# A change to a kernel

A Trainium2 kernel in Tile for eight cores. Each change is traced through the code before it is run; then its result is given, and at the end why.

## The inputs

From the reference program:

~~~python
D_MODEL = 2048
BATCH = 1
SEQ = 256
DEPTH = 2
POOL_WIDTH = D_MODEL // 2
POOL_WINDOWS = (2, 4, 8, 16)
POOL_GROUP = POOL_WIDTH // len(POOL_WINDOWS)
HEAD_DIM = 128
N_HEADS = (D_MODEL - POOL_WIDTH) // HEAD_DIM
N_KV = 2
GROUP_SIZE = N_HEADS // N_KV
ATT_WIDTH = N_HEADS * HEAD_DIM
KV_WIDTH = N_KV * HEAD_DIM
CMP_LEN = 32
CMP_STRIDE = 16
SLC_LEN = 64
SLC_TOPK = 16
WIN = 512
Q_BLOCK = 128
SLC_Q_CHUNK = 32
D_FF = -(-8 * D_MODEL // (3 * 256)) * 256
IN_COLS = POOL_WIDTH + ATT_WIDTH + 6 * KV_WIDTH + 3 * N_HEADS
NORM_EPS = 1e-6
NEG_INF = -1e30
FORCE_BONUS = 1e3
kernel_name = "hymba_pool_nsa_alibi_adaln_block"
_drawn_inputs = setup_float32
def setup_float32(seed: int = 0) -> dict:
    key = jax.random.key(0)
    ks = jax.random.split(key, 17)
    f32 = jnp.float32
    nrm = lambda k, shape, s: jax.random.normal(k, shape, f32) * s
    L = DEPTH
    return {
        "x": nrm(ks[0], (BATCH, SEQ, D_MODEL), 1.0),
        "c": nrm(ks[1], (BATCH, D_MODEL), 1.0),
        "w_ada": nrm(ks[2], (L, D_MODEL, 6 * D_MODEL), 0.5 * D_MODEL ** -0.5),
        "b_ada": nrm(ks[3], (L, 6 * D_MODEL), 0.02),
        "norm_g": 1.0 + nrm(ks[4], (L, 2, D_MODEL), 0.05),
        "w_in": nrm(ks[5], (L, D_MODEL, IN_COLS), D_MODEL ** -0.5),
        "q_gain": 1.0 + nrm(ks[6], (L, HEAD_DIM), 0.05),
        "k_gain": 1.0 + nrm(ks[7], (L, 3, HEAD_DIM), 0.05),
        "pe_cmp": nrm(ks[8], (L, 2, CMP_LEN, HEAD_DIM), 0.5),
        "w_cmp1": nrm(ks[9], (L, 2, CMP_LEN * HEAD_DIM, HEAD_DIM), (CMP_LEN * HEAD_DIM) ** -0.5),
        "w_cmp2": nrm(ks[10], (L, 2, HEAD_DIM, HEAD_DIM), HEAD_DIM ** -0.5),
        "w_pool": nrm(ks[11], (L, len(POOL_WINDOWS), POOL_GROUP, POOL_GROUP), POOL_GROUP ** -0.5),
        "pool_scale": 1.0 + nrm(ks[12], (L, POOL_WIDTH), 0.05),
        "w_out": nrm(ks[13], (L, D_MODEL, D_MODEL), D_MODEL ** -0.5),
        "w_gate_up": nrm(ks[14], (L, D_MODEL, 2 * D_FF), D_MODEL ** -0.5),
        "w_down": nrm(ks[15], (L, D_FF, D_MODEL), D_FF ** -0.5),
    }
def setup_float32(seed=0):
    import zlib
    import numpy as np
    out = dict(_drawn_inputs(seed))
    spreads = {}
    factors = {'q_gain': 8.0, 'k_gain': 8.0, 'pool_scale': 4.175}
    for name, (base, spread) in spreads.items():
        noise = np.random.default_rng([zlib.crc32(name.encode()), seed]).standard_normal(out[name].shape)
        drawn = base * np.exp(spread * noise) if base else spread * noise
        out[name] = __import__('jax').numpy.asarray(drawn.astype(out[name].dtype))
    for name, factor in factors.items():
        out[name] = (out[name] * factor).astype(out[name].dtype)
    return out
def setup_inputs():
    return {k: jnp.asarray(v).astype(jnp.bfloat16) for k, v in setup_float32(0).items()}
~~~

## The kernel

This version passes the check below.

~~~python
import numpy as np
import ml_dtypes
import concourse.bass as bass
from concourse import mybir
ALL = ("core_a", "core_b", "hbm")
AF = mybir.ActivationFunctionType
OP = mybir.AluOpType
AX = mybir.AxisListType
BF = mybir.dt.bfloat16
F32 = mybir.dt.float32
GROUPS = [list(range(8))]
T, D, L = 256, 2048, 2
FF = 704
EPS = 1e-6
NEG = -1e30
BLOCKS = [[0], [1]]
WINDOW_BYTES = 850_000
ORDER = """
O:r0A0,r0B0,kvA0,kvB0,rcA0,rcB0,r1A0,r1B0,yrA0,yrB0 00 01 mA- mB- i0 kA0 kB0 kA0 p0 qA0 kA0 qA0 kB0 kB0 kA0 qA0 qB0
kB0 uA0 qB0 uA0 aA0 qB0 uB0 aA0 aB0 aA0 uA0 uB0 aA0 aB0 uA0 uB0 02 aA0 aB0 uB0 03 aA0 aB0 04 aB0 aB0 oA0 oB0 nA0 nB0
gA0 gA0 gA0 gA0 gA0 gA0 gB0 gA0 gB0 gA0 gB0 gA0 gB0 gA0 gB0 gA0 gB0 gA0 gB0 gB0 dA0 gB0 gB0 dA0 gB0 dA0 gB0 dA0 dA0 05
dB0 dB0 dB0 sA0 dB0 dB0 LD O:r0A1,r0B1,kvA1,kvB1,rcA1,rcB1,r1A1,r1B1,yrA1 10 11 i1 p1 mA0 sB0 12 mB0 13 kA1 qA1 kB1
kA1 kA1 qA1 kB1 kB1 kA1 qA1 qB1 kB1 uA1 qB1 uA1 aA1 qB1 uB1 aA1 aB1 aA1 uA1 uB1 aA1 aB1 uA1 uB1 14 aA1 aB1 uB1 aA1 aB1
15 aB1 aB1 oA1 nA1 oB1 gA1 nB1 gA1 gA1 gA1 gA1 gB1 gA1 gB1 gA1 gB1 gA1 gB1 gA1 gB1 gA1 gB1 gA1 gB1 gA1 gB1 gB1 dA1 gB1
dA1 gB1 gB1 dA1 dA1 dB1 dA1 O:yrB1,frA1,frB1 dB1 dB1 dB1 sA1 dB1 fA1 sB1 fB1
"""
def input_shard_spec():
    return {
        "x": (None, None, ALL),
        "norm_g": (None, None, ALL),
        "w_out": (None, None, ALL),
        "w_down": (None, ALL, None),
        "w_pool": (None, ("core_a", "core_b"), None, "hbm"),
        "pool_scale": (None, ALL),
        "w_cmp1": (None, "core_b", None, None),
        "pe_cmp": (None, "core_b", None, None),
    }
def _tables():
    t = np.arange(T)
    alibi = np.zeros((8, 128, 2, 272), np.float32)
    end = np.arange(15) * 16 + 31
    for h in range(8):
        s = 2.0 ** -(h + 1)
        b = np.where(t[:, None] >= t[None, :], -s * (t[:, None] - t[None, :]), NEG)
        e = np.where(t[:, None] >= end[None, :], -s * (t[:, None] - end[None, :]), NEG)
        full = np.concatenate([b, e, np.zeros((T, 1))], 1)
        alibi[h] = full.reshape(2, 128, 272).transpose(1, 0, 2)
    pool = np.zeros((4, 128, 3, 128), np.float32)
    for gi, w in enumerate((2, 4, 8, 16)):
        lo = np.maximum(t + 1 - w, 0)
        cnt = (t + 1 - lo).astype(np.float32)
        a = ((t[:, None] >= lo[None, :]) & (t[:, None] <= t[None, :])) / cnt[None, :]
        a = a - np.eye(T)
        pool[gi, :, 0] = a[:128, :128]
        pool[gi, :, 1] = a[:128, 128:]
        pool[gi, :, 2] = a[128:, 128:]
    cols = np.zeros((8, 128, 16), np.float32)
    for c in range(8):
        r = c % 4
        isk = r in (0, 2)
        cols[c, :, 0] = -0.5 if isk else 0.0
        cols[c, :, 1] = 1.0 if r == 0 else 0.0
        cols[c, :, 2] = 1.0 if r == 2 else 0.0
        cols[c, :, 3] = 0.0 if isk else 1.0
        cols[c, :, 4] = (np.arange(128) >= 31).astype(np.float32)
        cols[c, :, 5] = 1.0
        cols[c, :, 6] = -0.5
        cols[c, :, 7] = -0.5
        for i in range(3):
            cols[c, 64 + 3 * c + i, 8 + i] = 1.0
    return alibi.astype(ml_dtypes.bfloat16), pool.astype(ml_dtypes.bfloat16), cols
def kernel(tc, ins, outs):
    nc = tc.nc
    out = outs[0]
    alibi_np, pool_np, cols_np = _tables()
    alibi_d = nc.inline_tensor(alibi_np, name="alibi_tab")
    pool_d = nc.inline_tensor(pool_np, name="pool_tab")
    cols_d = nc.inline_tensor(cols_np, name="cols_tab")
    ident_d = nc.inline_tensor(np.eye(128, dtype=np.float32), name="ident_tab")
    identb_d = nc.inline_tensor(np.eye(128, dtype=ml_dtypes.bfloat16), name="identb_tab")
    SYNC = mybir.DependencyInfo(mybir.DependencyClass.Sync, mybir.DependencyReason.DATA)
    stream = []
    def wdma(out_ap, in_ap, cost=1.0):
        d = nc.sync.dma_start(out=out_ap, in_=in_ap)
        n = 2 * cost
        for e in out_ap.shape:
            n *= e
        after = 0
        for prev, pn in reversed(stream):
            if after + n > WINDOW_BYTES:
                tc.add_manual_dep(d.ins, prev.ins.name, SYNC, reason="weight stream window")
                break
            after += pn
        stream.append((d, n))
        return d
    pid = nc.sync.partition_id()
    rr = pid % 4
    gg = pid // 4
    vpid = nc.vector.partition_id()
    cst = tc.sbuf_pool(name="cst", bufs=1)
    wp = tc.sbuf_pool(name="wp", bufs=1)
    ap_ = tc.sbuf_pool(name="act", bufs=1)
    ps_acc = tc.psum_pool(name="ps_acc", bufs=4)
    ps_sm = tc.psum_pool(name="ps_sm", bufs=4)
    with cst as cst, wp as wp, ap_ as act, ps_acc as ps_acc, ps_sm as ps_sm:
        def acc(shape, dt=F32):
            return ps_acc.tile(shape, dt, name="acc", tag="acc")
        def small(shape, dt=F32):
            return ps_sm.tile(shape, dt, name="smps", tag="smps")
        vr = cst.tile([58, 128], BF, name="vr")
        cols = cst.tile([128, 16], F32, name="cols")
        xa = cst.tile([128, 2, 256], BF, name="xa")
        identb = cst.tile([128, 128], BF, name="identb")
        ident = cst.tile([128, 128], F32, name="ident")
        nc.scalar.dma_start(out=vr[0:16, :], in_=ins["c"].rearrange("o (k p) -> (o k) p", p=128))
        nc.scalar.dma_start(out=identb[:], in_=identb_d[:, :])
        nc.scalar.dma_start(out=xa[:], in_=ins["x"][0].rearrange("(t p) f -> p t f", p=128))
        nc.scalar.dma_start(out=ident[:], in_=ident_d[:, :])
        nc.scalar.dma_start(out=vr[40:48, :], in_=ins["norm_g"].rearrange("l i (f p) -> (l i f) p", p=128))
        nc.scalar.dma_start(out=vr[48:50, :], in_=ins["q_gain"][:, :])
        nc.scalar.dma_start(out=vr[50:56, :], in_=ins["k_gain"].rearrange("l i p -> (l i) p"))
        nc.scalar.dma_start(out=vr[56:58, :], in_=ins["pool_scale"][:, :])
        def pid_loads():
            for l in range(L):
                nc.sync.dma_start(
                    out=vr[16 + 12 * l : 28 + 12 * l, :],
                    in_=ins["b_ada"][l : l + 1, :].rearrange("o (j c e) -> (o j) c e", j=6, c=8)[:, bass.ds(pid, 1), :].rearrange(
                        "j c (f p) -> j (c f) p", p=128
                    ),
                )
            nc.sync.dma_start(out=cols[:], in_=cols_d[bass.ds(pid, 1)].rearrange("o p n -> p (o n)"))
        ones = cst.tile([128, 1], BF, name="ones")
        nc.vector.memset(ones[:], 1.0)
        W = [dict() for _ in range(L)]
        def load_ada(l, j):
            t = wp.tile([128, 16, 256], BF, name=f"ada{j}", tag=f"ada{j % 3}")
            src = ins["w_ada"][l, :, bass.ds(pid * 256 + j * 2048, 256)].rearrange("(k p) n -> p k n", p=128)
            for k0, k1 in ((0, 6), (6, 11), (11, 16)):
                wdma(t[:, k0:k1], src[:, k0:k1])
            W[l]["ada", j] = t
        def col(l, o, n):
            return ins["w_in"][l][:, bass.ds(o, n)].rearrange("(k p) n -> p k n", p=128)
        def load_kv(l):
            hg = wp.tile([128, 16, 88], BF, name="w_hg")
            wdma(hg[:, :, 0:64], col(l, (rr // 2) * 256 + gg * 128 + (rr % 2) * 64 + 2048, 64), 2.0)
            wdma(hg[:, :, 64:88], ins["w_in"][l][:, 3584:3608].rearrange("(k p) n -> p k n", p=128), 2.0)
            mn = wp.tile([128, 16, 128], BF, name="w_mn")
            for h in (0, 8):
                wdma(mn[:, h : h + 8], col(l, rr * 256 + gg * 128 + 2560, 128)[:, h : h + 8], 2.0)
            c1 = wp.tile([64, 32, 128], BF, name="w_c1")
            c1s = ins["w_cmp1"][l, 0].rearrange("(l h d) n -> h d l n", l=32, h=2)[bass.ds(rr % 2, 1)].rearrange("h d l n -> d (h l) n")
            if l == 0:
                wdma(pe_raw[0:32, :], pe_src(0))
                wdma(pe_raw[32:64, :], pe_src(1))
            for h in (0, 16):
                wdma(c1[:, h : h + 16], c1s[:, h : h + 16], 2.0)
            W[l].update(hg=hg, mn=mn, c1=c1)
        def load_qu(l):
            wq = wp.tile([128, 16, 128], BF, name="w_q")
            for h in (0, 8):
                wdma(wq[:, h : h + 8], col(l, pid * 128 + 1024, 128)[:, h : h + 8], 2.0)
            c2 = wp.tile([128, 2, 128], BF, name="w_c2")
            wdma(c2[:], ins["w_cmp2"][l].rearrange("i p n -> p i n"))
            if l == 0:
                wdma(alibi[:], alibi_d[bass.ds(pid, 1)].rearrange("o p t n -> p (o t) n"))
                wdma(ptab[:], pool_d[bass.ds(pid // 2, 1)].rearrange("o p t n -> p (o t) n"))
            wu = wp.tile([128, 16, 256], BF, name="w_u")
            wdma(wu[:, 0:8], col(l, (pid // 2) * 256, 256)[:, 0:8])
            wdma(wu[:, 8:16], col(l, (pid // 2) * 256, 256)[:, 8:16])
            wpl = wp.tile([128, 2, 128], BF, name="w_pl")
            wdma(wpl[:], ins["w_pool"][l, 0].rearrange("(k p) n -> p k n", p=128))
            W[l].update(q=wq, u=wu, c2=c2, pl=wpl)
        def load_out(l):
            wo = wp.tile([128, 16, 256], BF, name="w_o")
            src = ins["w_out"][l].rearrange("(k p) n -> p k n", p=128)
            wdma(wo[:, 0:8], src[:, 0:8])
            wdma(wo[:, 8:16], src[:, 8:16])
            W[l]["o"] = wo
        def load_gu(l):
            ts = {}
            for c0, cn, cw in ((0, 256, 256), (256, 448, 512)):
                for h in range(2):
                    t = wp.tile([128, 8, 2, cw], BF, name=f"w_gu{c0}_{h}")
                    for k in range(0, 8, 2):
                        kk = h * 8 + k
                        s = ins["w_gate_up"][l, kk * 128 : (kk + 2) * 128, :].rearrange("(k p) (s c n) -> p k s c n", p=128, s=2, c=8)
                        for q in range(2):
                            wdma(t[:, k : k + 2, q, 0:cn], s[:, :, q, bass.ds(pid, 1), c0 : c0 + cn].rearrange("p k c n -> p k (c n)"))
                    ts[c0, h] = t
            W[l]["gu"] = ts
        def load_down(l):
            ts = []
            last = wp.tile([128, 2048], BF, name="w_dl")
            (nc.gpsimd if l == 0 else nc.vector).memset(last[64:128, :], 0.0)
            wdma(last[0:64, :], ins["w_down"][l, 640:704, :])
            for q in range(4):
                t = wp.tile([128, 5, 512], BF, name=f"w_d{q}")
                src = ins["w_down"][l, 0:640, q * 512 : q * 512 + 512].rearrange("(k p) n -> p k n", p=128)
                wdma(t[:, 0:3], src[:, 0:3])
                wdma(t[:, 3:5], src[:, 3:5])
                ts.append(t)
            W[l]["d"] = (ts, last)
        AT = []
        for b, blk in enumerate(BLOCKS):
            AT.append(cst.tile([128, 6, 128 * len(blk)], BF, name=f"A{b}"))
            nc.gpsimd.memset(AT[b][64:128, 5, :], 0.0)
        for l in range(L):
            load_ada(l, 0)
            if l == 0:
                pid_loads()
            load_ada(l, 1)
            if l == 0:
                pe_raw = cst.tile([64, 64], BF, name="pe_raw")
                def pe_src(i):
                    return ins["pe_cmp"][i, 0].rearrange("l (h d) -> l h d", h=2)[:, bass.ds(rr % 2, 1), :].rearrange("l h d -> l (h d)")
                alibi = cst.tile([128, 2, 272], BF, name="alibi")
                ptab = cst.tile([128, 3, 128], BF, name="ptab")
            load_kv(l)
            load_qu(l)
            load_ada(l, 2)
            load_out(l)
            load_ada(l, 3)
            load_ada(l, 4)
            load_gu(l)
            if l == 0:
                load_down(l)
            load_ada(l, 5)
        vps = small([128, 58], BF)
        nc.tensor.transpose(vps[:], vr[:], identb[0:58, 0:58])
        vc = cst.tile([128, 58], F32, name="vc")
        nc.vector.tensor_copy(vc[:], vps[:])
        th = cst.tile([128, 16], F32, name="cth")
        nc.scalar.activation(th[:], vc[:, 0:16], AF.Tanh, scale=0.5)
        cs = cst.tile([128, 16], F32, name="cs")
        nc.vector.scalar_tensor_tensor(out=cs[:], in0=th[:], scalar=1.0, in1=vc[:, 0:16], op0=OP.add, op1=OP.mult)
        cond = cst.tile([128, 16], BF, name="cond")
        nc.vector.tensor_scalar(out=cond[:], in0=cs[:], scalar1=0.5, scalar2=None, op0=OP.mult)
        qg = cst.tile([128, 2], F32, name="qg")
        nc.vector.tensor_scalar(out=qg[:], in0=vc[:, 48:50], scalar1=128.0**-0.5, scalar2=None, op0=OP.mult)
        mg = cst.tile([128, 2], F32, name="mg")
        for l in range(L):
            k = 50 + 3 * l
            nc.vector.tensor_scalar(out=mg[:, l : l + 1], in0=vc[:, k + 1 : k + 2], scalar1=cols[:, 1:2], scalar2=cols[:, 3:4], op0=OP.mult, op1=OP.add)
            nc.vector.scalar_tensor_tensor(
                out=mg[:, l : l + 1], in0=vc[:, k + 2 : k + 3], scalar=cols[:, 2:3], in1=mg[:, l : l + 1], op0=OP.mult, op1=OP.add
            )
        peT = cst.tile([64, 64], BF, name="peT")
        xps = small([128, 2, 256], BF)
        for tt in range(2):
            for ft in range(2):
                nc.tensor.transpose(xps[:, ft, tt * 128 : tt * 128 + 128], xa[:, tt, ft * 128 : ft * 128 + 128], identb[:])
        X = []
        for b, blk in enumerate(BLOCKS):
            n = 128 * len(blk)
            xt = act.tile([128, 2, n], F32, name=f"x{b}_0")
            nc.vector.tensor_copy(xt[:], xps[:, :, blk[0] * 128 : blk[0] * 128 + n])
            X.append(xt)
        MOD = [dict() for _ in range(L)]
        def ada(l, j):
            w = W[l]["ada", j]
            p = small([128, 2])
            for ft in range(2):
                for k in range(16):
                    nc.tensor.matmul(p[:, ft : ft + 1], lhsT=w[:, k, ft * 128 : ft * 128 + 128], rhs=cond[:, k : k + 1], start=k == 0, stop=k == 15)
            m = cst.tile([128, 2], F32, name=f"mod{l}_{j}")
            c0 = 16 + 12 * l + 2 * j
            nc.vector.tensor_tensor(out=m[:], in0=p[:], in1=vc[:, c0 : c0 + 2], op=OP.add)
            if j in (1, 4):
                g0 = 40 + 4 * l + (0 if j == 1 else 2)
                nc.vector.scalar_tensor_tensor(out=m[:], in0=m[:], scalar=1.0, in1=vc[:, g0 : g0 + 2], op0=OP.add, op1=OP.mult)
            if j == 5:
                nc.vector.tensor_scalar(out=m[:], in0=m[:], scalar1=0.5, scalar2=None, op0=OP.mult)
            MOD[l][j] = m
        SHAPE = dict(
            r0=("rcv0", lambda n: 2 * (n + 1) + n // 64),
            r1=("rcv1", lambda n: 2 * (n + 1) + n // 64),
            kv=("rkv", lambda n: n + 32),
            rc=("b8", lambda n: 2 * n),
            yr=("yr", lambda n: 2 * n),
            fr=("rcv0", lambda n: 2 * n),
        )
        BLK = {}
        def open_block(*keys):
            close_block()
            dst = []
            for nm, b in keys:
                tag, w = SHAPE[nm]
                dst.append(act.tile([128, 8, w(128 * len(BLOCKS[b]))], BF, name=f"{nm}_{b}", tag=f"{tag}_{b}"))
            ctx = tc.collective(replica_groups=GROUPS, shared_outs=[d[:] for d in dst], sems=len(keys))
            cc = ctx.__enter__()
            BLK["ctx"], BLK["cc"] = ctx, cc
            for k, d, sem in zip(keys, dst, cc.sems):
                BLK[k] = (d, sem)
        def close_block():
            ctx = BLK.pop("ctx", None)
            if ctx is not None:
                ctx.__exit__(None, None, None)
        def gather(key, src):
            dst, sem = BLK.pop(key)
            cc = BLK["cc"]
            inc = cc.remote_dma_broadcast_einops(
                dst[:].bitcast(mybir.dt.uint16), src.bitcast(mybir.dt.uint16), remote_sem=sem, repeat="R p f -> S p R f")
            cc.wait_inc(sem, inc, acquire=[dst[:]])
            return dst
        def alltoall(key, src):
            dst, sem = BLK.pop(key)
            cc = BLK["cc"]
            inc = cc.remote_dma_broadcast_einops(dst[:], src, remote_sem=sem, rearrange="R p S f -> S p R f")
            cc.wait_inc(sem, inc, acquire=[dst[:]])
            return dst
        def rsq(p, m, scale, expo, nm):
            n = p.shape[0]
            t = act.tile([n, m], F32, name=f"{nm}_ms")
            nc.vector.tensor_scalar(out=t[:], in0=p, scalar1=scale, scalar2=EPS, op0=OP.mult, op1=OP.add)
            o = act.tile([n, m], F32, name=f"{nm}_rs")
            nc.gpsimd.tensor_tensor(out=o[:], in0=t[:], in1=expo, op=OP.pow)
            return o
        def bcast(r, blk_n, nm, psum=None):
            p = small([128, 128 * blk_n])
            for i in range(blk_n):
                nc.tensor.matmul(p[:, i * 128 : i * 128 + 128], lhsT=r[:, i : i + 1].to_broadcast([128, 128]), rhs=ident[:], start=True, stop=True)
            return p
        def norm_send(l, b, which):
            nb = len(BLOCKS[b])
            n = 128 * nb
            xt = X[b]
            w = 2 * (n + 1)
            wt = w + 2 * nb
            snd = act.tile([128, wt], BF, name=f"snd{b}")
            sv = snd[:, 0:w].rearrange("p (f n) -> p f n", f=2)
            gp, sh = MOD[l][1 if which == 0 else 4], MOD[l][0 if which == 0 else 3]
            sq = act.tile([128, 2, n], BF, name=f"xsq{b}")
            nc.scalar.activation(sq[:], xt[:], AF.Square)
            p = small([128, nb])
            for i in range(nb):
                for ft in range(2):
                    nc.tensor.matmul(p[:, i : i + 1], lhsT=sq[:, ft, i * 128 : i * 128 + 128], rhs=ones[:], start=ft == 0, stop=ft == 1)
            for ft in range(2):
                nc.vector.tensor_scalar(out=sv[:, ft, 0:n], in0=xt[:, ft, :], scalar1=gp[:, ft : ft + 1], scalar2=None, op0=OP.mult)
            nc.vector.tensor_copy(sv[:, :, n : n + 1], sh[:].rearrange("p (f o) -> p f o", o=1))
            nc.vector.tensor_copy(snd[:, w:wt].bitcast(F32), p[:])
            R[b] = gather((f"r{which}", b), snd[:])
        def rstd(b, which):
            nb = len(BLOCKS[b])
            n = 128 * nb
            rcv = R[b]
            w = 2 * (n + 1)
            ss = act.tile([128, nb], F32, name=f"ss{b}")
            nc.vector.tensor_reduce(out=ss[:], in_=rcv[:, :, w : w + 2 * nb].bitcast(F32).rearrange("p r t -> p t r"), axis=AX.X, op=OP.add)
            r = rsq(ss[:], nb, 1.0 / D, cols[:, 6 : 6 + nb], f"x{b}")
            yield
            bp = bcast(r, nb, "x")
            bc = act.tile([128, n], F32, name=f"rbc{which}_{b}", tag=f"rbc_{b}")
            nc.scalar.copy(bc[:], bp[:])
            BC[b] = bc
        def ktile(rcv, k, n):
            r, ft = k // 2, k % 2
            return rcv[:, r, ft * (n + 1) : ft * (n + 1) + n + 1]
        def proj_mm(b, lhs, m):
            n = 128 * len(BLOCKS[b])
            p = acc([128, n + 1])
            for k in range(16):
                nc.tensor.matmul(p[0:m, :], lhsT=lhs(k), rhs=ktile(R[b], k, n), start=k == 0, stop=k == 15)
            return p
        def proj_ev(b, p, m, nm):
            n = 128 * len(BLOCKS[b])
            bias = act.tile([128, 1], F32, name=f"{nm}_b{b}")
            nc.vector.tensor_copy(bias[0:m], p[0:m, n : n + 1])
            t = act.tile([128, n], F32, name=f"{nm}_t{b}", tag={"u0": f"hg_t{b}", "u1": f"mn_t{b}", "q": f"gs{b}_0"}.get(nm, f"{nm}_t{b}"))
            nc.vector.tensor_tensor(out=t[0:m], in0=p[0:m, 0:n], in1=BC[b][0:m, :], op=OP.mult)
            return t, bias
        def headnorm(t, bias, b, gain, expo, dst, nm):
            nb = len(BLOCKS[b])
            n = 128 * nb
            sq = act.tile([128, n], BF, name=f"{nm}_sq{b}")
            nc.scalar.activation(sq[:], t[:], AF.Square, bias=bias[:])
            yield
            p = small([128, nb])
            for i in range(nb):
                nc.tensor.matmul(p[:, i : i + 1], lhsT=sq[:, i * 128 : i * 128 + 128], rhs=ones[:], start=True, stop=True)
            r = rsq(p[:], nb, 1.0 / 128, expo, f"{nm}{b}")
            m = t
            nc.vector.tensor_scalar(out=m[:], in0=t[:], scalar1=bias[:], scalar2=None, op0=OP.add)
            yield
            bp = bcast(r, nb, nm)
            nc.vector.scalar_tensor_tensor(out=dst, in0=m[:], scalar=gain, in1=bp[:], op0=OP.mult, op1=OP.mult)
        def pe_bias(l):
            if l == 0:
                peps = small([64, 64], BF)
                nc.tensor.transpose(peps[:], pe_raw[:], identb[0:64, 0:64])
                nc.vector.tensor_copy(peT[:], peps[:])
            p = small([128, 1])
            for i in range(32):
                nc.tensor.matmul(p[:], lhsT=W[l]["c1"][:, i, :], rhs=peT[:, 32 * l + i : 32 * l + i + 1], start=i == 0, stop=i == 31)
            t = act.tile([128, 1], F32, name="hidpe")
            nc.vector.tensor_copy(t[:], p[:])
            KV[l]["hidpe"] = t
        KV = [dict() for _ in range(L)]
        R, BC = {}, {}
        def dims(b):
            n = 128 * len(BLOCKS[b])
            if len(BLOCKS) == 1:
                return n, 0, 15
            return (n, 0, 7) if b == 0 else (n, 7, 15)
        def kv_stage(l, b):
            n, jl, jh = dims(b)
            nb = n // 128
            t0 = BLOCKS[b][0] * 128
            nj = jh - jl
            kvw = n + 32
            kch = KV[l]["kch"]
            snd = act.tile([128, kvw], BF, name=f"kvs{b}")
            if 2 * nj < 32:
                nc.gpsimd.memset(snd[:, n + 2 * nj : kvw], 0.0)
            rs = rstd(b, 0)
            next(rs)
            ph = proj_mm(b, lambda k: W[l]["hg"][:, k, :], 88)
            pm = proj_mm(b, lambda k: W[l]["mn"][:, k, :], 128)
            for _ in rs:
                pass
            tm, bm = proj_ev(b, pm, 128, "mn")
            hn = headnorm(tm, bm, b, mg[:, l : l + 1], expo2[:, 0:nb], snd[:, 0:n], "mn")
            next(hn)
            t, bias = proj_ev(b, ph, 88, "hg")
            nc.scalar.activation(kch[:, t0 : t0 + n], t[0:64, :], AF.Identity, bias=bias[0:64])
            yield
            next(hn)
            yield
            hp = small([128, nj])
            for i in range(32):
                nc.tensor.matmul(
                    hp[:], lhsT=W[l]["c1"][:, i, :], rhs=kch[:, i + 16 * jl : i + 16 * (jh - 1) + 1 : 16], start=i == 0, stop=i == 31
                )
            nc.vector.tensor_scalar(
                out=snd[:, n : n + 2 * nj].bitcast(F32), in0=hp[:], scalar1=KV[l]["hidpe"][:], scalar2=0.5, op0=OP.add, op1=OP.mult
            )
            gr = act.tile([128, n], F32, name=f"gr{b}")
            nc.vector.tensor_scalar(out=gr[64:88, :], in0=t[64:88, :], scalar1=bias[64:88], scalar2=None, op0=OP.add)
            yield
            for _ in hn:
                pass
            KV[l]["rk", b] = gather(("kv", b), snd[:])
            gp = small([128, nb, 3])
            for i in range(nb):
                nc.tensor.matmul(gp[:, i, :], lhsT=gr[64:88, i * 128 : i * 128 + 128], rhs=cols[64:88, 8:11], start=True, stop=True)
            gt = act.tile([128, nb, 3], F32, name=f"gt{b}")
            nc.scalar.activation(gt[:], gp[:], AF.Tanh, scale=0.5)
            gates = act.tile([128, nb, 3], F32, name=f"gates{b}")
            nc.vector.tensor_scalar(out=gates[:], in0=gt[:], scalar1=1.0, scalar2=0.5, op0=OP.add, op1=OP.mult)
            if BLOCKS[b][0] == 0:
                nc.vector.tensor_scalar(out=gates[:, 0, 0:1], in0=gates[:, 0, 0:1], scalar1=cols[:, 4:5], scalar2=None, op0=OP.mult)
            KV[l]["gates", b] = gates
        def q_stage(l, b):
            nb = len(BLOCKS[b])
            n = 128 * nb
            s2 = act.tile([128, 2 * n], BF, name=f"s2_{b}")
            KV[l]["s2", b] = s2
            pq = proj_mm(b, lambda k: W[l]["q"][:, k, :], 128)
            tq, bq = proj_ev(b, pq, 128, "q")
            qT = act.tile([128, n], BF, name=f"qT{b}")
            KV[l]["qT", b] = qT
            hn = headnorm(tq, bq, b, qg[:, l : l + 1], cols[:, 6 : 6 + nb], qT[:], "q")
            next(hn)
            yield
            next(hn)
            yield
            for _ in hn:
                pass
        def u_stage(l, b):
            nb = len(BLOCKS[b])
            n = 128 * nb
            s2 = KV[l]["s2", b]
            pu0 = proj_mm(b, lambda k: W[l]["u"][:, k, 0:128], 128)
            uT = act.tile([128, 2, n], BF, name=f"uT{b}")
            tu, bu = proj_ev(b, pu0, 128, "u0")
            nc.scalar.activation(uT[:, 0, :], tu[:], AF.Identity, bias=bu[:])
            yield
            pu1 = proj_mm(b, lambda k: W[l]["u"][:, k, 128:256], 128)
            tu, bu = proj_ev(b, pu1, 128, "u1")
            nc.scalar.activation(uT[:, 1, :], tu[:], AF.Identity, bias=bu[:])
            yield
            zp = small([128, nb, 128])
            for i in range(nb):
                for ct in range(2):
                    nc.tensor.matmul(zp[:, i, :], lhsT=uT[:, ct, i * 128 : i * 128 + 128], rhs=W[l]["pl"][:, ct, :], start=ct == 0, stop=ct == 1)
            z = act.tile([128, nb, 128], BF, name=f"z{b}")
            nc.scalar.copy(z[:], zp[:])
            KV[l]["z", b] = z
            yield
            pp = small([128, n])
            for i, tt in enumerate(BLOCKS[b]):
                o = pp[:, i * 128 : i * 128 + 128]
                zt = zfind(l, tt)
                if tt == 0:
                    nc.tensor.matmul(o, lhsT=zt, rhs=ptab[:, 0, :], start=True, stop=True)
                else:
                    nc.tensor.matmul(o, lhsT=zfind(l, 0), rhs=ptab[:, 1, :], start=True, stop=False)
                    nc.tensor.matmul(o, lhsT=zt, rhs=ptab[:, 2, :], start=False, stop=True)
            nc.vector.tensor_scalar(out=s2[:, 0:n], in0=pp[:], scalar1=vc[:, 56 + l : 57 + l], scalar2=None, op0=OP.mult)
        def zfind(l, tt):
            for b, blk in enumerate(BLOCKS):
                if tt in blk:
                    return KV[l]["z", b][:, blk.index(tt), :]
        def kfind(l, kt):
            for b, blk in enumerate(BLOCKS):
                if kt in blk:
                    return KV[l]["kv", b], KV[l]["v", b], blk.index(kt)
        def attend(l, b):
            n, jl, jh = dims(b)
            nj = jh - jl
            nb = n // 128
            s2, gates, qT, kcT = KV[l]["s2", b], KV[l]["gates", b], KV[l]["qT", b], KV[l]["kcT"]
            rk = KV[l]["rk", b]
            kv = act.tile([128, 4, n + 32], BF, name=f"kvg{b}")
            nc.vector.tensor_copy(
                kv[:].bitcast(mybir.dt.uint16), rk[:].bitcast(mybir.dt.uint16)[:, bass.ds((vpid // 4) * 4, 4), :]
            )
            KV[l]["kv", b] = kv
            v = act.tile([128, nb, 2, 128], BF, name=f"v{b}")
            KV[l]["v", b] = v
            hv = kv[:, :, n : n + 2 * nj].bitcast(F32)
            hs = act.tile([128, 2, nj], F32, name=f"hs{b}")
            nc.vector.tensor_tensor(out=hs[:], in0=hv[:, 0:4:2, :], in1=hv[:, 1:4:2, :], op=OP.add)
            th = act.tile([128, 2, nj], F32, name=f"hth{b}")
            nc.scalar.activation(th[:], hs[:], AF.Tanh)
            hb = act.tile([128, 2, nj], BF, name=f"hb{b}")
            nc.vector.scalar_tensor_tensor(out=hb[:], in0=th[:], scalar=1.0, in1=hs[:], op0=OP.add, op1=OP.mult)
            SP = {}
            for i, tt in enumerate(BLOCKS[b]):
                nk = tt + 1
                sp = acc([128, 2, nk * 128])
                SP[i] = sp
                for s in range(2):
                    nc.tensor.matmul(sp[:, s, :], lhsT=identb[:], rhs=alibi[:, tt, 0 : nk * 128], start=True, stop=False)
                    for kt in range(nk):
                        kk, _, ki = kfind(l, kt)
                        nc.tensor.matmul(
                            sp[:, s, kt * 128 : kt * 128 + 128],
                            lhsT=qT[:, i * 128 : i * 128 + 128],
                            rhs=kk[:, 2 * s, ki * 128 : ki * 128 + 128],
                            start=False,
                            stop=kt == nk - 1,
                        )
            NM, SM, PP = {}, {}, {}
            for i, tt in enumerate(BLOCKS[b]):
                NM[i] = act.tile([128, 3], F32, name=f"nm{tt}")
                nc.vector.tensor_reduce(out=NM[i][:, 1:3], in_=SP[i][:], axis=AX.X, op=OP.max, negate=True)
            yield
            vps_ = small([128, nb, 2, 128], BF)
            for i in range(nb):
                for s in range(2):
                    nc.tensor.transpose(vps_[:, i, s, :], kv[:, 1 + 2 * s, i * 128 : i * 128 + 128], identb[:])
            kp = small([128, nj])
            nc.tensor.matmul(kp[:], lhsT=W[l]["c2"][:, 0, :], rhs=hb[:, 0, :], start=True, stop=True)
            ksq = act.tile([128, nj], BF, name=f"ksq{b}")
            nc.scalar.activation(ksq[:], kp[:], AF.Square)
            kf = act.tile([128, nj], F32, name=f"kf{b}")
            nc.vector.tensor_copy(kf[:], kp[:])
            vp = small([nj, 128])
            nc.tensor.matmul(vp[:], lhsT=hb[:, 1, :], rhs=W[l]["c2"][:, 1, :], start=True, stop=True)
            for i, tt in enumerate(BLOCKS[b]):
                nk = tt + 1
                SM[i] = act.tile([128, 3], F32, name=f"sm{tt}")
                PP[i] = act.tile([128, 2, nk * 128], BF, name=f"P{tt}")
                for s in range(2):
                    nc.scalar.activation(PP[i][:, s, :], SP[i][:, s, :], AF.Exp, bias=NM[i][:, 1 + s : 2 + s], accum_out=SM[i][:, 1 + s : 2 + s])
            nc.vector.tensor_copy(v[:], vps_[:])
            vcm = act.tile([nj, 128], BF, name=f"vcm{b}")
            nc.vector.tensor_copy(vcm[:], vp[:])
            KV[l]["cmp"].append((vcm, jl, jh))
            yield
            ss_ = small([nj, 1])
            nc.tensor.matmul(ss_[:], lhsT=ksq[:], rhs=ones[:], start=True, stop=True)
            r = rsq(ss_[:], 1, 1.0 / 128, cols[0:nj, 6:7], f"kc{b}")
            yield
            bp = small([128, nj])
            nc.tensor.matmul(bp[:], lhsT=r[:].to_broadcast([nj, 128]), rhs=ident[0:nj, 0:nj], start=True, stop=True)
            nc.vector.scalar_tensor_tensor(out=kcT[:, jl:jh], in0=kf[:], scalar=vc[:, 50 + 3 * l : 51 + 3 * l], in1=bp[:], op0=OP.mult, op1=OP.mult)
            for i, tt in enumerate(BLOCKS[b]):
                nk = tt + 1
                njt = 7 if (len(BLOCKS) == 2 and b == 0) else 15
                cmps = KV[l]["cmp"][: (1 if njt == 7 else None)]
                P, sm, nm = PP[i], SM[i], NM[i]
                cp = small([128, 16])
                nc.tensor.matmul(cp[:, 0:njt], lhsT=identb[:], rhs=alibi[:, tt, 256 : 256 + njt], start=True, stop=False)
                nc.tensor.matmul(cp[:, 0:njt], lhsT=qT[:, i * 128 : i * 128 + 128], rhs=kcT[:, 0:njt], start=False, stop=True)
                nc.vector.tensor_reduce(out=nm[:, 0:1], in_=cp[:, 0:njt], axis=AX.X, op=OP.max, negate=True)
                Pc = act.tile([128, 16], BF, name=f"Pc{tt}")
                nc.scalar.activation(Pc[:, 0:njt], cp[:, 0:njt], AF.Exp, bias=nm[:, 0:1], accum_out=sm[:, 0:1])
                w = act.tile([128, 3], F32, name=f"w{tt}")
                nc.vector.reciprocal(w[:, 1:3], sm[:, 1:3])
                nc.vector.tensor_tensor(out=w[:, 1:3], in0=w[:, 1:3], in1=gates[:, i, 1:3], op=OP.mult)
                for s in range(2):
                    nc.vector.tensor_scalar(out=P[:, s, :], in0=P[:, s, :], scalar1=w[:, 1 + s : 2 + s], scalar2=None, op0=OP.mult)
                nc.vector.reciprocal(w[:, 0:1], sm[:, 0:1])
                nc.vector.tensor_tensor(out=w[:, 0:1], in0=w[:, 0:1], in1=gates[:, i, 0:1], op=OP.mult)
                nc.vector.tensor_scalar(out=Pc[:, 0:njt], in0=Pc[:, 0:njt], scalar1=w[:, 0:1], scalar2=None, op0=OP.mult)
                yield
                tp = small([128, 2 * nk + len(cmps), 128], BF)
                for s in range(2):
                    for kt in range(nk):
                        nc.tensor.transpose(tp[:, s * nk + kt, :], P[:, s, kt * 128 : kt * 128 + 128], identb[:])
                for ci, (_, a0, a1) in enumerate(cmps):
                    nc.tensor.transpose(tp[0 : a1 - a0, 2 * nk + ci, :], Pc[:, a0:a1], identb[:])
                PT = act.tile([128, 2 * nk, 128], BF, name=f"PT{tt}")
                nc.vector.tensor_copy(PT[:], tp[:, 0 : 2 * nk, :])
                PTc = act.tile([16, len(cmps), 128], BF, name=f"PTc{tt}")
                for ci, (_, a0, a1) in enumerate(cmps):
                    nc.scalar.copy(PTc[0 : a1 - a0, ci, :], tp[0 : a1 - a0, 2 * nk + ci, :])
                yield
                op_ = small([128, 128])
                first = True
                for s in range(2):
                    for kt in range(nk):
                        _, vv, vi = kfind(l, kt)
                        nc.tensor.matmul(op_[:], lhsT=vv[:, vi, s, :], rhs=PT[:, s * nk + kt, :], start=first, stop=False)
                        first = False
                for ci, (vcm_, a0, a1) in enumerate(cmps):
                    nc.tensor.matmul(op_[:], lhsT=vcm_[:], rhs=PTc[0 : a1 - a0, ci, :], start=False, stop=ci == len(cmps) - 1)
                nc.scalar.copy(s2[:, n + i * 128 : n + i * 128 + 128], op_[:])
            KV[l]["rc", b] = gather(("rc", b), s2[:])
        def out_stage(l, b):
            n = 128 * len(BLOCKS[b])
            rc = KV[l]["rc", b]
            p = acc([128, 2, n])
            for ft in range(2):
                for s in range(2):
                    for r in range(8):
                        nc.tensor.matmul(
                            p[:, ft, :],
                            lhsT=W[l]["o"][:, s * 8 + r, ft * 128 : ft * 128 + 128],
                            rhs=rc[:, r, s * n : s * n + n],
                            start=s == 0 and r == 0,
                            stop=s == 1 and r == 7,
                        )
            xn = act.tile([128, 2, n], F32, name=f"x{b}_1")
            g1 = MOD[l][2]
            for ft in range(2):
                nc.vector.scalar_tensor_tensor(out=xn[:, ft, :], in0=p[:, ft, :], scalar=g1[:, ft : ft + 1], in1=X[b][:, ft, :], op0=OP.mult, op1=OP.add)
            X[b] = xn
        def tails(l, h, k):
            t = W[l]["gu"][256, h]
            nc.scalar.copy(t[:, k : k + 4, 0, 448:512], t[:, k : k + 4, 1, 384:448])
        def gu_stage(l, b):
            n = 128 * len(BLOCKS[b])
            A = AT[b]
            KV[l]["A", b] = A
            gu = W[l]["gu"]
            rs = rstd(b, 1)
            next(rs)
            for i in range(6):
                p = acc([128, 2, n + 1])
                m = 128 if i < 5 else 64
                for h in range(2 if i < 5 else 1):
                    for k in range(16):
                        g = gu[0 if i < 2 else 256, k // 8]
                        c0 = i * 128 if i < 2 else i * 128 - 256
                        lhs = g[:, k % 8, h if i < 5 else 0, c0 : c0 + 128]
                        nc.tensor.matmul(p[:, h, :], lhsT=lhs, rhs=ktile(R[b], k, n), start=k == 0, stop=k == 15)
                    if h == 0 and i < 5:
                        yield
                if i == 0:
                    for _ in rs:
                        pass
                bc = BC[b]
                bb = act.tile([128, 3], F32, name=f"gub{b}", tag=f"gub{b}_{i % 2}")
                gs = act.tile([128, 2, n], F32, name=f"gs{b}", tag=f"gs{b}_{i % 2}")
                if i < 5:
                    nc.vector.tensor_copy(bb[:, 0:2], p[:, :, n])
                    nc.vector.tensor_tensor(out=gs[:], in0=p[:, :, 0:n], in1=bc[:].rearrange("p (o n) -> p o n", o=1).to_broadcast([128, 2, n]), op=OP.mult)
                else:
                    nc.vector.tensor_copy(bb[0:m, 0:1], p[0:m, 0, n : n + 1])
                    nc.vector.tensor_copy(bb[0:m, 1:2], p[64 : 64 + m, 0, n : n + 1])
                    nc.vector.tensor_tensor(out=gs[0:m, 0, :], in0=p[0:m, 0, 0:n], in1=bc[0:m, :], op=OP.mult)
                    nc.vector.tensor_tensor(out=gs[0:m, 1, :], in0=p[64 : 64 + m, 0, 0:n], in1=bc[64 : 64 + m, :], op=OP.mult)
                nc.vector.tensor_scalar(out=bb[0:m, 2:3], in0=bb[0:m, 0:1], scalar1=0.5, scalar2=None, op0=OP.mult)
                th = act.tile([128, n], F32, name=f"th{b}", tag=f"th{b}_{i % 2}")
                nc.scalar.activation(th[0:m], gs[0:m, 0, :], AF.Tanh, scale=0.5, bias=bb[0:m, 2:3])
                gb = gs[:, 0, :]
                nc.scalar.activation(gb[0:m], gs[0:m, 0, :], AF.Identity, bias=bb[0:m, 0:1])
                if b == 0 and 2 <= i < 4:
                    tails(l, i - 2, 0)
                    tails(l, i - 2, 4)
                yield
                nc.vector.scalar_tensor_tensor(out=th[0:m], in0=th[0:m], scalar=1.0, in1=gb[0:m], op0=OP.add, op1=OP.mult)
                nc.vector.scalar_tensor_tensor(out=A[0:m, i, :], in0=gs[0:m, 1, :], scalar=bb[0:m, 1:2], in1=th[0:m], op0=OP.add, op1=OP.mult)
        def down_stage(l, b):
            n = 128 * len(BLOCKS[b])
            A = KV[l]["A", b]
            snd = act.tile([128, 8, 2 * n], BF, name=f"ys{b}", tag=f"b8_{b}")
            d, last = W[l]["d"]
            for s in range(8):
                p = acc([128, 2 * n])
                for ft in range(2):
                    for k in range(6):
                        c0 = s * 256 + ft * 128
                        lhs = d[c0 // 512][:, k, c0 % 512 : c0 % 512 + 128] if k < 5 else last[:, c0 : c0 + 128]
                        nc.tensor.matmul(p[:, ft * n : ft * n + n], lhsT=lhs, rhs=A[:, k, :], start=k == 0, stop=k == 5)
                if s % 2:
                    nc.scalar.copy(snd[:, s, :], p[:])
                else:
                    nc.vector.tensor_copy(snd[:, s, :], p[:])
                if s % 2:
                    yield
            KV[l]["yr", b] = alltoall(("yr", b), snd[:])
        def sum_stage(l, b):
            n = 128 * len(BLOCKS[b])
            rc = KV[l]["yr", b]
            p = acc([128, 2 * n])
            for r in range(8):
                nc.tensor.matmul(p[:], lhsT=identb[:], rhs=rc[:, r, :], start=r == 0, stop=r == 7)
            xn = act.tile([128, 2, n], F32, name=f"x{b}_0")
            g2 = MOD[l][5]
            for ft in range(2):
                nc.vector.scalar_tensor_tensor(
                    out=xn[:, ft, :], in0=p[:, ft * n : ft * n + n], scalar=g2[:, ft : ft + 1], in1=X[b][:, ft, :], op0=OP.mult, op1=OP.add
                )
            X[b] = xn
        def final(b):
            nb = len(BLOCKS[b])
            snd = act.tile([128, nb, 256], BF, name=f"fs{b}", tag=f"b8_{b}")
            for i in range(nb):
                p = small([128, 256])
                for ft in range(2):
                    nc.tensor.transpose(p[:, ft * 128 : ft * 128 + 128], X[b][:, ft, i * 128 : i * 128 + 128], ident[:])
                nc.vector.tensor_copy(snd[:, i, :], p[:])
            FIN[b] = gather(("fr", b), snd[:].rearrange("p t f -> p (t f)"))
        FIN = {}
        def store(b):
            for i, tt in enumerate(BLOCKS[b]):
                eng = nc.sync if b % 2 == 0 else nc.scalar
                eng.dma_start(
                    out=out[0, tt * 128 : tt * 128 + 128, :].rearrange("p (r f) -> p r f", r=8),
                    in_=FIN[b][:, :, i * 256 : i * 256 + 256],
                )
        expo2 = cst.tile([128, 2], F32, name="expo2")
        for i in range(2):
            nc.vector.tensor_copy(expo2[:, i : i + 1], cols[:, 0:1])
        def warm(n):
            p = small([128, 512])
            for _ in range(n):
                nc.tensor.matmul(p[:], lhsT=identb[:], rhs=xa[:].rearrange("p t f -> p (t f)"), start=True, stop=True)
        def run(g, n=1000):
            for _ in range(n):
                try:
                    next(g)
                except StopIteration:
                    return
        def go(seq, **gens):
            for w in seq.split():
                if w[0] == "w":
                    warm(int(w[1:]))
                elif w[:2] == "O:":
                    open_block(*((k[:2], "AB".index(k[2])) for k in w[2:].split(",")))
                elif w[0] in "0123456789":
                    ada(int(w[0]), int(w[1]))
                elif w in gens and callable(gens[w]):
                    gens[w]()
                else:
                    w, _, n = w.partition("*")
                    run(gens[w], int(n or 1))
            for w, g in gens.items():
                if not callable(g):
                    for _ in g:
                        raise ValueError(f"stage {w} was left unfinished")
        def begin(l):
            KV[l]["kch"] = act.tile([64, 256], BF, name="kch")
            KV[l]["kcT"] = act.tile([128, 16], BF, name="kcT")
            KV[l]["cmp"] = []
        E = mybir.EngineType
        with tc.manual_schedule(engines={E.PE, E.DVE, E.Activation, E.Pool}):
            gens = {}
            for l in range(L):
                for x, b in (("A", 0), ("B", 1)):
                    for nm, fn in dict(k=kv_stage, q=q_stage, u=u_stage, a=attend, g=gu_stage, d=down_stage).items():
                        gens[f"{nm}{x}{l}"] = fn(l, b)
                    gens[f"o{x}{l}"] = lambda l=l, b=b: out_stage(l, b)
                    gens[f"n{x}{l}"] = lambda l=l, b=b: norm_send(l, b, 1)
                    gens[f"s{x}{l}"] = lambda l=l, b=b: sum_stage(l, b)
                    gens[f"m{x}{l}"] = lambda l=l, b=b: norm_send(l + 1, b, 0)
                    gens[f"f{x}{l}"] = lambda b=b: final(b)
                gens[f"p{l}"] = lambda l=l: pe_bias(l)
                gens[f"i{l}"] = lambda l=l: begin(l)
            gens["LD"] = lambda: load_down(1)
            gens["mA-"] = lambda: norm_send(0, 0, 0)
            gens["mB-"] = lambda: norm_send(0, 1, 0)
            go(ORDER, **gens)
            close_block()
            store(0)
            store(1)
~~~

## The check

Each version is built for the chip and then run in the instruction-level simulator with its race detector on. The run must end, and the outputs must be finite and agree with the reference within bounds. A version can fail by a data race, a semaphore race, a deadlock, NaN or inf, wrong values, a read of memory that it has not written, or a refusal by the build. The simulator fills memory that was never written with NaN and refuses most reads of bytes that still belong to an earlier tile. Tile gives a tile its slot at its first write; tiles of one tag take their slots in the order in which the code first writes them, while other ready work may be reordered; a deadlock over slots is found when the kernel is built. The race detector takes semaphore waits and drains, with what follows from them, as order. Queue order serves between TensorE's matmuls and transposes, except in the row-tile case below; on another engine it does not order a compute instruction's write after an earlier compute instruction's read, whatever the distance. It also counts as data races, when nothing orders them, two engines on one PSUM bank and 32-partition quadrant, reads included; two matmuls from different row tiles of one tiling mode into one bank and quadrant; and two Pool instructions in which different Q7 cores both read or both write the same 16 partitions, the cores being counted from each operand's start partition. A wait on an engine's compute instruction covers its earlier compute instructions. Most reads of SBUF or PSUM bytes last written under another tensor's name are refused, padding included.

## Change 1, to the kernel above

~~~diff
--- before.py
+++ after.py
@@ -16,13 +16,14 @@
 BLOCKS = [[0], [1]]
 WINDOW_BYTES = 850_000
 ORDER = """
-O:r0A0,r0B0,kvA0,kvB0,rcA0,rcB0,r1A0,r1B0,yrA0,yrB0 00 01 mA- mB- i0 kA0 kB0 kA0 p0 qA0 kA0 qA0 kB0 kB0 kA0 qA0 qB0
-kB0 uA0 qB0 uA0 aA0 qB0 uB0 aA0 aB0 aA0 uA0 uB0 aA0 aB0 uA0 uB0 02 aA0 aB0 uB0 03 aA0 aB0 04 aB0 aB0 oA0 oB0 nA0 nB0
-gA0 gA0 gA0 gA0 gA0 gA0 gB0 gA0 gB0 gA0 gB0 gA0 gB0 gA0 gB0 gA0 gB0 gA0 gB0 gB0 dA0 gB0 gB0 dA0 gB0 dA0 gB0 dA0 dA0 05
-dB0 dB0 dB0 sA0 dB0 dB0 LD O:r0A1,r0B1,kvA1,kvB1,rcA1,rcB1,r1A1,r1B1,yrA1 10 11 i1 p1 mA0 sB0 12 mB0 13 kA1 qA1 kB1
-kA1 kA1 qA1 kB1 kB1 kA1 qA1 qB1 kB1 uA1 qB1 uA1 aA1 qB1 uB1 aA1 aB1 aA1 uA1 uB1 aA1 aB1 uA1 uB1 14 aA1 aB1 uB1 aA1 aB1
-15 aB1 aB1 oA1 nA1 oB1 gA1 nB1 gA1 gA1 gA1 gA1 gB1 gA1 gB1 gA1 gB1 gA1 gB1 gA1 gB1 gA1 gB1 gA1 gB1 gA1 gB1 gB1 dA1 gB1
-dA1 gB1 gB1 dA1 dA1 dB1 dA1 O:yrB1,frA1,frB1 dB1 dB1 dB1 sA1 dB1 fA1 sB1 fB1
+O:r0A0,r0B0,kvA0,kvB0,rcA0,rcB0,r1A0,r1B0,yrA0 00 01 mA- mB- i0 w6 kA0 kB0 qB0 qA0 qB0 kA0 kB0 p0 qA0 kA0 uA0 kA0 qB0
+qA0 02 kB0 uA0 aA0 kB0 aA0 uA0 uB0 aA0 uA0 uB0 aA0 aB0 04 aA0 aB0 aA0 aB0 uB0 03 aB0 uB0 w1 aB0 oA0 aB0 w1 nA0 w6 oB0
+gA0 gA0 nB0 gA0 gA0 gA0 gA0 gA0 gA0 gA0 gA0 gA0 gA0 gB0 gB0 gB0 dA0 05 dA0 dA0 10 dA0 dA0
+O:r0A1,kvA1,yrB0,r0B1,rcA1,kvB1,r1A1 gB0 gB0 gB0 gB0 gB0 sA0 i1 p1 gB0 gB0 gB0 gB0 11 mA0 dB0 dB0 dB0 kA1 qA1 kA1 kA1
+qA1 dB0 kA1 dB0 LD qA1 12 uA1 uA1 sB0 aA1 uA1 aA1 mB0 uA1 aA1 13 aA1 14 aA1 kB1 aA1 qB1 uB1 kB1 kB1 qB1 uB1 oA1 kB1
+qB1 uB1 nA1 O:rcB1,r1B1,yrA1,yrB1,frA1,frB1 uB1 w6 aB1 aB1 gA1 aB1 gA1 aB1 gA1 aB1 gA1 aB1 gA1 gA1 gA1 gA1 gA1 gA1 gA1
+gA1 oB1 dA1 nB1 dA1 dA1 gB1 gB1 gB1 gB1 gB1 gB1 gB1 gB1 gB1 gB1 gB1 gB1 dA1 dA1 15 dB1 dB1 dB1 dB1 dB1 sA1 w1 fA1 w1
+sB1 w1 fB1
 """
 def input_shard_spec():
     return {
~~~

### Trace

1. The one hunk rewrites `ORDER`; no kernel function changes.
   - Layer 0, first half: block 1 drops `yrB0`. `w6`/`w1` warm matmuls appear (tag `smps`, reads `identb`, `xa`). `qB0`, `uA0`, `02`, `04`, `03` move, touching tags `gs*_0`, `hg_t*`, `mn_t*`, `ada*`.
   - Layer 0, second half: `nB0` comes after two `gA0`; `dA0` and `10` come early. Block 2 opens `r0A1,kvA1,yrB0,r0B1,rcA1,kvB1,r1A1` (tags `rcv0_*`, `rkv_*`, `yr_1`, `b8_0`, `rcv1_0`) before most `gB0`.
   - Layer 1: stream A runs ahead of stream B. `kB1`, `qB1`, `uB1` are interleaved anew, and `LD` moves. Block 3 opens `rcB1,r1B1,yrA1,yrB1,frA1,frB1`.

2. Is any generator run too few times, so that `was left unfinished` raises?
   - `kv_stage` has 3 yields and needs 4 calls; `q_stage` needs 3, `u_stage` 4, `attend` 6 (three yields plus two in a one-trip loop).
   - `gu_stage` has 5×2+1 yields and needs 12; `down_stage` needs 5.
   - New counts in layer 0: `kA0` 4, `kB0` 4, `qA0` 3, `qB0` 3, `uA0` 4, `uB0` 4, `aA0` 6, `aB0` 6, `gA0` 2+10, `gB0` 3+5+4, `dA0` 5.
   - In layer 1, `kB1` is 1+2+1, `qB1` 3, `uB1` 3 before the third `O:` and 1 after.
   These agree with the yields.

3. Does a gather meet a closed block? Block 1's nine keys are taken by `mA-`, `mB-`, the last `kA0`/`kB0`, the last `aA0`/`aB0`, `nA0`, `nB0` and the fifth `dA0`, all ahead of the second `O:`. Block 2's keys go to `mA0`, `kA1`, the fifth `dB0`, `mB0`, `aA1`, `kB1` and `nA1`, all ahead of the third `O:`. Each key is popped while its own block is open.

4. Do opened receive tiles reuse slots with readers still to come?
   - `rcA1` takes `b8_0` after `ysA0` was sent by the fifth `dA0`.
   - `r1A1` takes `rcv1_0` after the twelfth `gA0`.
   - `rcB1` takes `b8_1` after the fifth `dB0`.
   - `frB1` takes `rcv0_1` while one `uB1` remains. That fourth call computes `pp` from `z` and `ptab` and scales it into `s2`; `R[1]` is read in calls 1 and 2, which come earlier.
   The receive slots close.

5. Does the weight stream wait on work behind it? Tag `ada{j % 3}` makes load 1_0 wait for `03`, 1_1 for `04`, 1_2 for `05`, 1_3 for `10`, 1_4 for `11` and 1_5 for `12`. In the new order `03` and `04` precede `10` and `11`, `05` precedes `12`, and `10`/`11` precede `13`/`14`. `gu` of layer 1 waits for the eleventh `gB0`, ahead of every `gA1`. `LD` follows the fifth `dB0`. No cycle arises there.

6. Warm calls: `small([128, 512])` F32 is 2,048 bytes, one bank, written by TensorE only. `xa` and `identb` are written by DMA. Nothing reads the result, so the slot returns.

7. Next, the work tiles that share one slot. The pool is `ap_ = tc.sbuf_pool(name="act", bufs=1)`, and `proj_ev` names tags by `{"u0": f"hg_t{b}", "u1": f"mn_t{b}", "q": f"gs{b}_0"}`. So `u_stage` call 1 writes a new tile in the single `hg_t{b}` slot, and call 2 in `mn_t{b}`. The previous `hg_t{b}` tile is `t` of `kv_stage`: written in call 1 by `proj_ev(b, ph, 88, "hg")`, then read in call 3 by `nc.vector.tensor_scalar(out=gr[64:88, :], in0=t[64:88, :], ...)`. The previous `mn_t{b}` tile is `m = t` in `headnorm`, last read in call 4 by `in0=m[:]`.
   The question is therefore whether `u` call 1 always follows `k` call 3, and `u` call 2 follows `k` call 4.

8. Layer 0, A: the calls read `kA0`, …, `kA0`, …, `kA0 uA0 kA0`, later `uA0`. Call 1 of `uA0` follows `kA0` call 3, and call 2 follows call 4. The margin is exact but sufficient.
   Layer 0, B: the first `uB0` follows the fourth `kB0`.
   Layer 1, A: all four `kA1` precede `12 uA1 uA1`.
   These three close.

9. Layer 1, B: the string is `14 aA1 kB1 aA1 qB1 uB1 kB1 kB1 qB1 uB1 oA1 kB1`. The first `kB1` anywhere is the one after `14 aA1`.
   - `kB1` call 1 writes `hg_t1` and yields after the `kch` activation.
   - `qB1` call 1 uses `gs1_0`, which is free since the eleventh `gB0`.
   - `uB1` call 1 runs `nc.vector.tensor_tensor(out=t[0:m], in0=p[0:m, 0:n], ...)` into a new tile tagged `hg_t1`. That is its first write, so it needs the slot now.
   - `kB1` call 2 follows, then `kB1` call 3 with the `gr` read of the old `hg_t1`.

10. Can the scheduler place the `gr` read ahead of the `u0` write? The stages run under `tc.manual_schedule(engines={E.PE, E.DVE, E.Activation, E.Pool})`, and both instructions are on `nc.vector`, so DVE keeps the written order: `u0` write, then `gr` read. The old tile is released only after all its accessors, `gr` among them. The `u0` write waits for that release, and `gr` stands behind the write on the same engine. With `bufs=1` there is no second slot, so the cycle is closed.

11. The same pattern repeats: the second `uB1` writes `u1` in `mn_t1` before `kB1` call 4, whose final `scalar_tensor_tensor` still reads `m`. It is a second cycle on DVE, behind the first.

12. Weighing: block keys, receive slots, the weight stream and warm calls close. The `hg_t1` cycle depends on no timing, since both sides are fixed in DVE order, and slot deadlocks are found at build. No value, race or NaN can show before that. The forecast is a deadlock over slot `hg_t1`, at the first `uB1`.

Verdict before the run: it deadlocks (chance of passing: 3 in 100).

### Result

The version deadlocked.

~~~text
concourse.bass_interp.DeadlockException: Deadlock detected!
Tile u0_t1_2711 (needed by I-2712, InstTensorTensor from kernel.py::371) is waiting for a slot of tag 'hg_t1' of pool 'act' (bufs=1); all of that tag's slots are held by hg_t1_2656.
If the tiles on a line above must be live at the same time, raise bufs= for their tag or give some of them another tag.
Core 0, ins I-2713, InstActivation from kernel.py::477 deadlocked waiting for instruction I-2712, InstTensorTensor from kernel.py::371 to complete in instruction I-2713
Core 0, ins I-2717, InstTensorScalarPtr from kernel.py::315 deadlocked waiting for instruction I-2712, InstTensorTensor from kernel.py::371 to start in instruction I-2717
Core 0, ins I-2719, InstTensorTensor from kernel.py::317 deadlocked waiting for instruction I-2717, InstTensorScalarPtr from kernel.py::315 to complete in instruction I-2719
Core 0, ins I-2720, InstTensorScalarPtr from kernel.py::384 deadlocked waiting for instruction I-2717, InstTensorScalarPtr from kernel.py::315 to start in instruction I-2720
Core 0, ins I-2754, InstTensorScalarPtr from kernel.py::435 deadlocked waiting for instruction I-2720, InstTensorScalarPtr from kernel.py::384 to start in instruction I-2754
Core 0, ins I-2756, InstTensorScalarPtr from kernel.py::439 deadlocked waiting for instruction I-2754, InstTensorScalarPtr from kernel.py::435 to start in instruction I-2756
Core 0, ins I-2760, InstTensorScalarPtr from kernel.py::315 deadlocked waiting for instruction I-2756, InstTensorScalarPtr from kernel.py::439 to start in instruction I-2760
Core 0, ins I-2762, InstTensorTensor from kernel.py::317 deadlocked waiting for instruction I-2760, InstTensorScalarPtr from kernel.py::315 to complete in instruction I-2762
Core 0, ins I-2762, InstTensorTensor from kernel.py::317 deadlocked waiting for instruction I-2719, InstTensorTensor from kernel.py::317 to start in instruction I-2762
Core 0, ins I-2763, InstTensorScalarPtr from /op
~~~

## Trying a fix

Steps 9 and 10 found it: I-2712 is the `u0` write of `u0_t1_2711`, and `hg_t1_2656` holds tag `hg_t1`, `bufs=1`. Step 11 adds `mn_t1`. The first `uB1` must follow the third `kB1`, the second the fourth; layer 1's `ORDER` needs only that.

~~~diff
--- before.py
+++ after.py
@@ -21,5 +21,5 @@
 gA0 gA0 nB0 gA0 gA0 gA0 gA0 gA0 gA0 gA0 gA0 gA0 gA0 gB0 gB0 gB0 dA0 05 dA0 dA0 10 dA0 dA0
 O:r0A1,kvA1,yrB0,r0B1,rcA1,kvB1,r1A1 gB0 gB0 gB0 gB0 gB0 sA0 i1 p1 gB0 gB0 gB0 gB0 11 mA0 dB0 dB0 dB0 kA1 qA1 kA1 kA1
-qA1 dB0 kA1 dB0 LD qA1 12 uA1 uA1 sB0 aA1 uA1 aA1 mB0 uA1 aA1 13 aA1 14 aA1 kB1 aA1 qB1 uB1 kB1 kB1 qB1 uB1 oA1 kB1
+qA1 dB0 kA1 dB0 LD qA1 12 uA1 uA1 sB0 aA1 uA1 aA1 mB0 uA1 aA1 13 aA1 14 aA1 kB1 aA1 qB1 kB1 kB1 uB1 qB1 oA1 kB1 uB1
 qB1 uB1 nA1 O:rcB1,r1B1,yrA1,yrB1,frA1,frB1 uB1 w6 aB1 aB1 gA1 aB1 gA1 aB1 gA1 aB1 gA1 aB1 gA1 gA1 gA1 gA1 gA1 gA1 gA1
 gA1 oB1 dA1 nB1 dA1 dA1 gB1 gB1 gB1 gB1 gB1 gB1 gB1 gB1 gB1 gB1 gB1 gB1 dA1 dA1 15 dB1 dB1 dB1 dB1 dB1 sA1 w1 fA1 w1
~~~

The `gr` read now precedes the `u0` write, and the last read of `m` precedes the `u1` write, so both slots are released in time. The counts stay 4, 3 and 4, and the second `uB1` still reads `R[1]` before `frB1` takes `rcv0_1`. The risk left is a fault elsewhere in the new order that the build stopped short of; the keys, modulation tiles and attention order show none. Chance of passing: 86 in 100.

The patched version passed the check.

The patched version passed, so no later fault stopped the check; it was not run on a chip. The patch cures the fault. It gives up the early place of two `uB1` calls; the rest of the change stays. Separate tags for `u0` and `u1` would be another place to mend, at the price of SBUF. The two moves ran together, so neither is proven alone.

## Why change 1 failed

The deciding rule is that a slot goes to a new tile only after every access to the old one, while `tc.manual_schedule` keeps DVE in written order. It comes from Tile's slot handling and shows in the message. In the starting kernel all four `kB1` calls precede the first `uB1` in layer 1, which protected both shared tags.

On a chip. The build stops while the instructions are being ordered, so no program exists and nothing reaches a chip.

The trace in hindsight. Steps 9 and 10 decided it and hold. Recounted, the call counts of step 2 hold as well: 4 for `k` and `u`, 3 for `q`, 6 for `a`, 12 for `g`, 5 for `d`.

The second cycle, of step 11, follows from the printed order, but the message prints only `hg_t1`, so the failing run does not show it. The patched version lacks it, because its second `uB1` follows the fourth `kB1`. Its pass also agrees with the places closed in steps 3 to 6, which the patch left as they were.

To carry over. When a hand-written issue order interleaves generator stages that share a `bufs=1` tag, check for each stream that no access to the old tile stands behind the first write of the new one, whether in the order of the same engine or through an instruction on another engine that waits for something behind that write.
